# A change to a kernel

A Trainium2 kernel in Tile for eight cores. Each change is traced through the code before it is run; then its result is given, and at the end why.

## The inputs

From the reference program:

~~~python
D_MODEL = 1024
BATCH = 1
SEQ = 1024
DEPTH = 1
CTX_LEN = 256
GRID_W = 64
FOURIER_GROUPS = 4
FOURIER_GROUP_DIM = 128
FOURIER_WIDTH = FOURIER_GROUPS * FOURIER_GROUP_DIM
MLA_HEADS = 8
QK_NOPE_DIM = 64
QK_ROPE_DIM = 32
V_HEAD_DIM = 64
Q_LORA_RANK = 256
KV_LORA_RANK = 128
MIX_WIDTH = FOURIER_WIDTH + MLA_HEADS * V_HEAD_DIM
KV_COL = FOURIER_WIDTH + Q_LORA_RANK
IN_WIDTH = FOURIER_WIDTH + Q_LORA_RANK + KV_LORA_RANK + QK_ROPE_DIM
D_FF = -(-8 * D_MODEL // (3 * 256)) * 256
ROPE_BASE = 10000.0
NORM_EPS = 1e-6
Q_BLOCK = 128
kernel_name = "hybrid_fnet_mla_dit_block"
_drawn_inputs = setup_float32
def setup_float32(seed: int = 0) -> dict:
    key = jax.random.key(0)
    ks = jax.random.split(key, 20)
    f32 = jnp.float32
    def w(k, shape, fan_in):
        return jax.random.normal(k, shape, f32) * fan_in ** -0.5
    def gain(k, shape):
        return 1.0 + 0.1 * jax.random.normal(k, shape, f32)
    return {
        "x": jax.random.normal(ks[0], (BATCH, SEQ, D_MODEL), f32),
        "c": jax.random.normal(ks[1], (BATCH, D_MODEL), f32),
        "ctx": jax.random.normal(ks[2], (BATCH, CTX_LEN, D_MODEL), f32),
        "c_ctx": jax.random.normal(ks[3], (D_MODEL,), f32),
        "w_ada": w(ks[4], (DEPTH, D_MODEL, 6 * D_MODEL), D_MODEL),
        "b_ada": 0.02 * jax.random.normal(ks[5], (DEPTH, 6 * D_MODEL), f32),
        "g_pre_mix": gain(ks[6], (DEPTH, D_MODEL)),
        "g_post_mix": gain(ks[7], (DEPTH, D_MODEL)),
        "g_pre_ffn": gain(ks[8], (DEPTH, D_MODEL)),
        "g_post_ffn": gain(ks[9], (DEPTH, D_MODEL)),
        "w_in": w(ks[10], (DEPTH, D_MODEL, IN_WIDTH), D_MODEL),
        "g_q_a": gain(ks[11], (DEPTH, Q_LORA_RANK)),
        "w_q_b": w(ks[12], (DEPTH, Q_LORA_RANK, MLA_HEADS * (QK_NOPE_DIM + QK_ROPE_DIM)), Q_LORA_RANK),
        "g_kv_a": gain(ks[13], (DEPTH, KV_LORA_RANK)),
        "w_kv_b": w(ks[14], (DEPTH, KV_LORA_RANK, MLA_HEADS * (QK_NOPE_DIM + V_HEAD_DIM)), KV_LORA_RANK),
        "w_fourier": w(ks[15], (DEPTH, FOURIER_GROUPS, FOURIER_GROUP_DIM, FOURIER_GROUP_DIM), FOURIER_GROUP_DIM),
        "w_out": w(ks[16], (DEPTH, MIX_WIDTH, D_MODEL), MIX_WIDTH),
        "w_gate": w(ks[17], (DEPTH, D_MODEL, D_FF), D_MODEL),
        "w_up": w(ks[18], (DEPTH, D_MODEL, D_FF), D_MODEL),
        "w_down": w(ks[19], (DEPTH, D_FF, D_MODEL), D_FF),
    }
def setup_float32(seed=0):
    import zlib
    import numpy as np
    out = dict(_drawn_inputs(seed))
    spreads = {}
    factors = {'ctx': 4.186, 'g_q_a': 8.0}
    for name, (base, spread) in spreads.items():
        noise = np.random.default_rng([zlib.crc32(name.encode()), seed]).standard_normal(out[name].shape)
        drawn = base * np.exp(spread * noise) if base else spread * noise
        out[name] = __import__('jax').numpy.asarray(drawn.astype(out[name].dtype))
    for name, factor in factors.items():
        out[name] = (out[name] * factor).astype(out[name].dtype)
    return out
def setup_inputs():
    return {k: jnp.asarray(v).astype(jnp.bfloat16) for k, v in setup_float32(0).items()}
~~~

## The kernel

This version passes the check below.

~~~python
import math
from contextlib import ExitStack
import numpy as np
import ml_dtypes
import concourse.bass as bass
from concourse import mybir
from concourse.libnrt import PhysicalAddress, get_dma_mask_from_physical, logical_to_physical_core_id
BF = mybir.dt.bfloat16
F32 = mybir.dt.float32
ACT = mybir.ActivationFunctionType
ALU = mybir.AluOpType
AX = mybir.AxisListType
ALL = ("core_a", "core_b", "hbm")
RG = [list(range(8))]
EPS = 1e-6
T, D, F = 1024, 1024, 2816
KT = 8
NF = F // 256
def input_shard_spec():
    return {
        "x": (None, ALL, None),
        "c": (None, ALL),
        "c_ctx": (ALL,),
        "w_ada": (None, ALL, None),
        "ctx": (None, ALL, None),
        "w_kv_b": (None, None, ALL),
        "w_gate": (None, None, "hbm"),
        "w_up": (None, None, "hbm"),
        "w_down": (None, "hbm", None),
    }
def _tables():
    bf = ml_dtypes.bfloat16
    t = np.arange(T)
    ang = 2 * np.pi * ((t[:, None] * t[None, :]) % T) / T
    cs = np.cos(ang) / math.sqrt(T)
    sn = np.sin(ang) / math.sqrt(T)
    dft = np.zeros((8, 128, 4, 2, 2, 64), np.float32)
    for r in range(8):
        for k in range(4):
            for par in range(2):
                tau = slice(r * 128 + par, (r + 1) * 128, 2)
                dft[r, :, k, par, 0] = cs[k * 128:(k + 1) * 128, tau]
                dft[r, :, k, par, 1] = sn[k * 128:(k + 1) * 128, tau]
    c = np.arange(128)
    ac = 2 * np.pi * ((c[:, None] * c[None, :]) % 128) / 128
    cdft = np.concatenate([np.cos(ac), -np.sin(ac)], axis=1) / math.sqrt(128)
    half = 8
    inv = 10000.0 ** (-np.arange(half, dtype=np.float64) / half)
    row, col = t // 64, t % 64
    ar, acol = row[:, None] * inv[None], col[:, None] * inv[None]
    cos32 = np.concatenate([np.cos(ar), np.cos(ar), np.cos(acol), np.cos(acol)], 1)
    sin32 = np.concatenate([-np.sin(ar), np.sin(ar), -np.sin(acol), np.sin(acol)], 1)
    rope = np.concatenate([cos32, sin32], 1).reshape(8, 128, 64).astype(np.float32)
    ident = np.eye(128, dtype=np.float32)
    idd = np.zeros((128, 32), np.float32)
    idd[np.arange(64), np.arange(64) % 32] = 1.0
    consts = np.concatenate([ident, -ident, cdft, idd], axis=1)
    return (dft.reshape(8, 128, 1024).astype(bf), consts.astype(bf), rope)
def _phys(arm, r):
    return logical_to_physical_core_id(arm.logical - arm.logical % 8 + r, arm.node_id_4, trn_type="TRN2")
def _route(arm, r):
    ph = _phys(arm, r)
    pa = PhysicalAddress.from_phys(ph)
    return dict(pid=pa.pnc, routing_id=pa.rid, dma_engine_mask=get_dma_mask_from_physical(arm.pa.phys, ph))
def _engines(arm, src, dst):
    return bin(get_dma_mask_from_physical(_phys(arm, src), _phys(arm, dst))).count("1")
def kernel(tc, ins, outs):
    nc = tc.nc
    out = outs[0]
    V, S, G, P, SY = nc.vector, nc.scalar, nc.gpsimd, nc.tensor, nc.sync
    ET = mybir.EngineType
    dft_np, const_np, rope_np = _tables()
    dft_d = nc.inline_tensor(dft_np, name="dft_tab")
    const_d = nc.inline_tensor(const_np, name="const_tab")
    rope_d = nc.inline_tensor(rope_np, name="rope_tab")
    stack = ExitStack()
    sp = stack.enter_context(tc.sbuf_pool(name="sb", bufs=1))
    ps = stack.enter_context(tc.psum_pool(name="ps", bufs=1))
    def sb(shape, dt, name, **k):
        return sp.tile(shape, dt, name=name, **k)
    def psB(name, dt=F32):
        return ps.tile([128, 512 if dt == F32 else 1024], dt, name=name, tag="B", bufs=8)
    def flat(ap):
        return ap.rearrange("p a b -> p (a b)")
    cin = sb([128, 2], BF, "cin")
    rowsB = sb([59, 128], BF, "rowsB")
    rowsC = sb([24, 128], BF, "rowsC")
    consts = sb([128, 544], BF, "consts")
    ident, nident, cdft, idd = consts[:, 0:128], consts[:, 128:256], consts[:, 256:512], consts[0:64, 512:544]
    x_sb = sb([128, D], BF, "x_sb")
    ctx_sb = sb([64, D], BF, "ctx_sb")
    a1 = sb([128, 2048], BF, "a1", tag="tmp")
    a2 = sb([128, 4096], BF, "a2", tag="w8a")
    w_qkv = [sb([128, 4, 416], BF, f"w_qkv{i}") for i in range(2)]
    w_u = sb([128, KT, 512], BF, "w_u", tag="w8b")
    wq = sb([128, 2, 768], BF, "wq")
    wkv = sb([128, 128], BF, "wkv")
    rope = sb([128, 64], F32, "rope")
    dft = sb([128, 4, 256], BF, "dft")
    wf = sb([128, 4, 128], BF, "wf")
    wout = [sb([128, 4, D], BF, f"wout{i}") for i in range(2)]
    GCH = [(0, 4), (4, 4), (8, 3)]
    gate = [sb([128, KT, n * 128], BF, f"gate{f}") for f, n in GCH]
    up = [sb([128, KT, n * 128], BF, f"up{f}") for f, n in GCH]
    DCH = [(0, 4), (4, 4), (8, 3)]
    modall = sb([128, 9, 32], F32, "modall")
    kvT = sb([128, 8, 160], BF, "kvT")
    K = sb([128, 1280], BF, "K")
    Q = sb([128, T], BF, "Q")
    U = sb([128, 8, 512], BF, "U")
    m8 = sb([128, 9, 32], F32, "m8")
    attn = sb([128, 8, 64], BF, "attn")
    h2P = sb([128, KT, 128], BF, "h2P")
    yrecv = sb([128, D], BF, "yrecv")
    o_all = sb([128, 7, D], BF, "o_all")
    st = sb([128, 32], F32, "st")
    cols = sb([128, 83], F32, "cols")
    Vt = sb([128, 10, 65], BF, "Vt")
    mhalf = sb([128, 1], F32, "mhalf")
    phalf = sb([128, 1], F32, "phalf")
    wz = sb([128, 512], BF, "wz")
    ones = sb([128, 1], BF, "ones")
    V.memset(wz[:], 0.0)
    V.memset(st[:], 1.0)
    G.memset(mhalf[:], -0.5)
    G.memset(phalf[:], 0.5)
    G.memset(ones[:], 1.0)
    G.memset(Vt[:, :, 64:65], 1.0)
    G.memset(K[96:128, :], 0.0)
    G.memset(K[96:97, :], 1.0)
    G.memset(Q[96:128, :], 0.0)
    stack.enter_context(tc.manual_schedule(engines=None))
    w_ada, b_ada = ins["w_ada"], ins["b_ada"]
    wi = ins["w_in"][0].rearrange("(k p) c -> p k c", p=128)
    def rows(eng, dst, r0, n, src):
        eng.dma_start(out=dst[r0:r0 + n, :], in_=src.rearrange("(k p) -> k p", p=128))
    th = sb([128, 2], F32, "th")
    SY.dma_start(out=cin[:, 0:1], in_=ins["c"][0].rearrange("(p o) -> p o", o=1))
    S.dma_start(out=cin[:, 1:2], in_=ins["c_ctx"].rearrange("(p o) -> p o", o=1))
    SY.dma_start(out=a1[:], in_=w_ada[0, :, 0:2048])
    S.dma_start(out=x_sb[:], in_=ins["x"][0])
    S.activation(th[:], st[:, 30:32], ACT.Exp)
    rows(SY, rowsB, 0, 48, b_ada[0])
    rows(SY, rowsB, 48, 8, ins["g_pre_mix"][0])
    rows(SY, rowsB, 56, 1, ins["g_kv_a"][0])
    rows(SY, rowsB, 57, 2, ins["g_q_a"][0])
    SY.dma_start(out=ctx_sb[0:32, :], in_=ins["ctx"][0])
    G.dma_start(out=ctx_sb[32:64, :], in_=ins["ctx"][0])
    SY.dma_start(out=consts[:], in_=const_d[:, :])
    SY.dma_start(out=w_qkv[0][:, 0:2, :], in_=wi[:, 0:2, 512:928])
    cc_stack = ExitStack()
    cc = cc_stack.enter_context(tc.collective(
        replica_groups=RG,
        shared_outs=[modall[:, 0:8, :], kvT[:], K[64:96, :], Q[0:96, :], U[:], m8[:, 0:8, :], attn[:], h2P[:], yrecv[:], o_all[:]],
        sems=14))
    (s_mod, s_kv, s_q, s_u, s_m8, s_at, s_h2, s_y, *s_o) = cc.sems
    def warm(n):
        pw = psB("pw")
        for _ in range(n):
            P.matmul(pw[:], lhsT=wz[:, 0:128], rhs=wz[:], start=True, stop=True)
    xh = sb([128, D], BF, "xh", tag="xh")
    ch = sb([64, D], BF, "ch")
    warm(8)
    S.activation(th[:], cin[:], ACT.Exp, scale=-1.0)
    V.tensor_scalar(th[:], th[:], 1.0, None, ALU.add)
    hc = sb([128, 2], F32, "hc")
    V.reciprocal(hc[:], th[:])
    sil = sb([128, 2], BF, "sil")
    V.tensor_tensor(sil[:], hc[:], cin[:], ALU.mult)
    pm1 = psB("pm1")
    for j in range(16):
        P.matmul(pm1[:, j * 2:j * 2 + 2], lhsT=a1[:, j * 128:(j + 1) * 128], rhs=sil[:], start=True, stop=True)
    mod1 = sb([128, 32], F32, "mod1")
    V.tensor_copy(mod1[:], pm1[:, 0:32])
    S.copy(w_qkv[0][0:1, 2, 0:1], mod1[0:1, 0:1])
    i_mod = cc.remote_dma_broadcast_einops(modall[:, 0:8, :], mod1[:], remote_sem=s_mod, repeat="R p c -> S p R c")
    warm(4)
    prB = psB("prB", BF)
    P.transpose(prB[:, 0:59], rowsB[:], ident[0:59, 0:59])
    warm(4)
    V.tensor_tensor_reduce(out=xh[:, 0:512], in0=x_sb[:, 0:512], in1=x_sb[:, 0:512], scale=1.0 / D, scalar=EPS, op0=ALU.mult,
                           op1=ALU.add, accum_out=st[:, 0:1])
    S.activation(xh[:, 512:1024], x_sb[:, 512:1024], ACT.Square, scale=D ** -0.5, accum_out=st[:, 10:11])
    G.tensor_scalar(st[:, 0:1], st[:, 0:1], st[:, 10:11], None, ALU.add)
    G.tensor_tensor(st[:, 1:2], st[:, 0:1], mhalf[:], ALU.pow)
    V.tensor_copy(cols[:, 0:59], prB[:, 0:59])
    g_pre, g_kv, g_q = cols[:, 48:56], cols[:, 56:57], cols[:, 57:59]
    V.tensor_copy(modall[:, 8, :].rearrange("p (j c) -> p j c", c=2), cols[:, 0:16].unsqueeze(2).to_broadcast([128, 16, 2]))
    V.tensor_tensor_reduce(out=ch[:, 0:256], in0=ctx_sb[:, 0:256], in1=ctx_sb[:, 0:256], scale=1.0 / D, scalar=EPS, op0=ALU.mult,
                           op1=ALU.add, accum_out=st[0:64, 2:3])
    SY.dma_start(out=w_qkv[0][:, 2:4, :], in_=wi[:, 2:4, 512:928])
    for h in range(2):
        SY.dma_start(out=w_qkv[1][:, 2 * h:2 * h + 2, :], in_=wi[:, 4 + 2 * h:6 + 2 * h, 512:928])
    pid = SY.partition_id()
    SY.dma_start(out=rope[:], in_=rope_d[bass.ds(pid, 1), :, :].rearrange("o p c -> p (o c)"))
    SY.dma_start(out=wq[:], in_=ins["w_q_b"][0].rearrange("(k p) c -> p k c", p=128))
    SY.dma_start(out=wkv[:], in_=ins["w_kv_b"][0])
    for h in range(2):
        SY.dma_start(out=w_u[:, 4 * h:4 * h + 4, :], in_=wi[:, 4 * h:4 * h + 4, 0:512])
    SY.dma_start(out=a2[:, 0:1024], in_=w_ada[0, :, 2048:3072])
    rows(SY, rowsC, 0, 8, ins["g_pre_ffn"][0])
    rows(SY, rowsC, 8, 8, ins["g_post_mix"][0])
    rows(SY, rowsC, 16, 8, ins["g_post_ffn"][0])
    S.activation(ch[:, 256:1024], ctx_sb[:, 256:1024], ACT.Square, scale=D ** -0.5, accum_out=st[0:64, 11:12])
    G.tensor_scalar(st[0:64, 3:4], st[0:64, 2:3], st[0:64, 11:12], None, ALU.add)
    G.tensor_tensor(st[0:64, 3:4], st[0:64, 3:4], mhalf[0:64, :], ALU.pow)
    V.tensor_scalar(xh[:, 0:512], x_sb[:, 0:512], st[:, 1:2], None, ALU.mult)
    S.activation(xh[:, 512:1024], x_sb[:, 512:1024], ACT.Copy, scale=st[:, 1:2])
    xT = sb([128, KT, 128], BF, "xT", tag="xT")
    cT = sb([128, KT, 32], BF, "cT")
    pxt = [psB("pxt", BF) for _ in range(2)]
    for k in range(8):
        P.transpose(pxt[k // 4][:, (k % 4) * 128:(k % 4 + 1) * 128], xh[:, k * 128:(k + 1) * 128], ident)
    S.copy(flat(xT[:, 0:4, :]), pxt[0][:, 0:512])
    warm(1)
    cc.wait_inc(s_mod, i_mod, acquire=[modall[:, 0:8, :]])
    mods = sb([128, 16, 2], F32, "mods")
    V.tensor_reduce(flat(mods[:]), modall[:].rearrange("p r c -> p c r"), AX.X, ALU.add)
    Ac = sb([128, 8, 2], F32, "Ac")
    V.scalar_tensor_tensor(Ac[:], mods[:, 8:16, :], 1.0, g_pre.unsqueeze(2).to_broadcast([128, 8, 2]), ALU.add, ALU.mult)
    V.tensor_copy(flat(xT[:, 4:8, :]), pxt[1][:, 0:512])
    dc = sb([64, 32], BF, "dc")
    dcf = sb([64, 32], F32, "dcf")
    G.tensor_scalar(dcf[:], idd, st[0:64, 3:4], None, ALU.mult)
    G.tensor_copy(dc[:], dcf[:])
    G.tensor_tensor(dc[32:64, :], dcf[32:64, :], dc[32:64, :], ALU.subtract)
    hT = sb([128, KT, 128], BF, "hT", tag="hT")
    hcT = sb([128, KT, 32], BF, "hcT")
    hcf = sb([128, KT, 32], F32, "hcf")
    HORD = (3, 0, 4, 1, 5, 6, 2, 7)
    for k in HORD:
        if k < 3:
            S.activation(hT[:, k, :], xT[:, k, :], ACT.Identity, bias=mods[:, k, 0:1], scale=Ac[:, k, 0:1])
        else:
            V.tensor_scalar(hT[:, k, :], xT[:, k, :], Ac[:, k, 0:1], mods[:, k, 0:1], ALU.mult, ALU.add)
    pct, pkv, pkc, pqa = psB("pct"), psB("pkv"), psB("pkc"), [psB("pqa") for _ in range(2)]
    for n, k in enumerate(HORD):
        if n == 2:
            for k2 in range(KT):
                P.matmul(pct[:, k2 * 32:(k2 + 1) * 32], lhsT=ctx_sb[:, k2 * 128:(k2 + 1) * 128], rhs=dc[:], start=True, stop=True)
        w = w_qkv[k // 4][:, k % 4, :]
        P.matmul(pkv[:, 0:160], lhsT=hT[:, k, :], rhs=w[:, 256:416], start=(n == 0), stop=(n == 7))
        for c in range(2):
            P.matmul(pqa[c][:, 0:128], lhsT=w[:, c * 128:(c + 1) * 128], rhs=hT[:, k, :], start=(n == 0), stop=(n == 7))
    S.copy(flat(cT[:]), pct[:, 0:256])
    KS = [slice(4 * h, 4 * h + 4) for h in range(2)]
    for ks in KS:
        V.tensor_tensor(hcf[:, ks, :], cT[:, ks, :], Ac[:, ks, 1:2].to_broadcast([128, 4, 32]), ALU.mult)
    for ks in KS:
        V.tensor_tensor(hcT[:, ks, :], hcf[:, ks, :], mods[:, ks, 1:2].to_broadcast([128, 4, 32]), ALU.add)
    for k in range(8):
        P.matmul(pkc[0:32, 0:160], lhsT=hcT[:, k, :], rhs=w_qkv[k // 4][:, k % 4, 256:416], start=(k == 0), stop=(k == KT - 1))
    kvn = sb([128, 160], BF, "kvn")
    kvc = sb([32, 160], BF, "kvc")
    qaT = sb([128, 2, 128], BF, "qaT")
    sqq = sb([128, 2, 128], BF, "sqq")
    jq = sb([128, 512], F32, "jq", tag="jq")
    S.activation(jq[:, 0:128], pkv[:, 0:128], ACT.Square, scale=128 ** -0.5, accum_out=st[:, 4:5])
    V.tensor_scalar(qaT[:, 0, :], pqa[0][:, 0:128], g_q[:, 0:1], None, ALU.mult)
    V.tensor_scalar(qaT[:, 1, :], pqa[1][:, 0:128], g_q[:, 1:2], None, ALU.mult)
    S.activation(sqq[:, 0, :], pqa[0][:, 0:128], ACT.Square)
    S.activation(sqq[:, 1, :], pqa[1][:, 0:128], ACT.Square)
    S.activation(jq[0:32, 128:256], pkc[0:32, 0:128], ACT.Square, scale=128 ** -0.5, accum_out=st[0:32, 5:6])
    S.copy(kvc[:, 128:160], pkc[0:32, 128:160])
    G.tensor_scalar(st[:, 6:7], st[:, 4:5], EPS, None, ALU.add)
    G.tensor_tensor(st[:, 6:7], st[:, 6:7], mhalf[:], ALU.pow)
    cosb, sinb = rope[:, 0:32], rope[:, 32:64]
    t1 = sb([128, 32], F32, "t1")
    t2 = sb([128, 2, 2, 8], F32, "t2")
    kr4 = pkv[:, 128:160].rearrange("p (a h e) -> p a h e", a=2, h=2)
    sn4 = sinb.rearrange("p (a h e) -> p a h e", a=2, h=2)
    V.tensor_tensor(t1[:], pkv[:, 128:160], cosb, ALU.mult)
    V.tensor_tensor(t2[:, :, 0, :], kr4[:, :, 1, :], sn4[:, :, 0, :], ALU.mult)
    V.tensor_tensor(t2[:, :, 1, :], kr4[:, :, 0, :], sn4[:, :, 1, :], ALU.mult)
    V.tensor_tensor(kvn[:, 128:160], t1[:], t2[:].rearrange("p a h e -> p (a h e)"), ALU.add)
    S.activation(kvn[:, 0:128], pkv[:, 0:128], ACT.Copy, scale=st[:, 6:7])
    mine_kv = sb([128, 160], BF, "mine_kv")
    mine_kr = sb([96, 160], BF, "mine_kr")
    wq3 = wq[:].rearrange("p k (h c) -> p k h c", c=96)
    pqr, pss, pt, ptr, pqn = psB("pqr"), psB("pss"), psB("pt", BF), psB("ptr", BF), psB("pqn")
    for k in range(2):
        P.matmul(pqr[:, 0:256], lhsT=qaT[:, k, :], rhs=wq3[:, k, :, 64:96], start=(k == 0), stop=(k == 1))
    for c in range(2):
        P.matmul(pss[:, 0:1], lhsT=sqq[:, c, :], rhs=ones[:], start=(c == 0), stop=(c == 1))
    P.transpose(ptr[64:96, 0:128], kvn[:, 128:160], ident)
    P.transpose(ptr[64:96, 128:160], kvc[:, 128:160], ident[0:32, 0:32])
    S.copy(mine_kr[64:96, :], ptr[64:96, 0:160])
    V.tensor_scalar(st[0:32, 7:8], st[0:32, 5:6], EPS, None, ALU.add)
    V.tensor_scalar(st[:, 8:9], pss[:, 0:1], 1.0 / 256, EPS, ALU.mult, ALU.add)
    G.tensor_tensor(st[:, 7:9], st[:, 7:9], mhalf[:].to_broadcast([128, 2]), ALU.pow)
    S.activation(kvc[:, 0:128], pkc[0:32, 0:128], ACT.Copy, scale=st[0:32, 7:8])
    for k in range(2):
        P.matmul(pqn[:], lhsT=qaT[:, k, :], rhs=wq3[:, k, :, 0:64], start=(k == 0), stop=(k == 1))
    P.transpose(pt[:, 0:128], kvn[:, 0:128], ident)
    P.transpose(pt[:, 128:160], kvc[:, 0:128], ident[0:32, 0:32])
    qs = sb([128, 8, 96], BF, "qs")
    qt1 = sb([128, 8, 32], F32, "qt1")
    qt2 = sb([128, 8, 2, 2, 8], F32, "qt2")
    qs1 = sb([128, 8, 32], F32, "qs1")
    rq = st[:, 8:9]
    pr3 = pqr[:, 0:256].rearrange("p (h c) -> p h c", c=32)
    V.tensor_tensor(qt1[:], pr3, rope[:, 0:32].unsqueeze(1).to_broadcast([128, 8, 32]), ALU.mult)
    sn5 = rope[:, 32:64].rearrange("p (a b e) -> p a b e", a=2, b=2)
    q5 = pr3.rearrange("p h (a b e) -> p h a b e", a=2, b=2)
    for b in range(2):
        V.tensor_tensor(qt2[:, :, :, b, :], q5[:, :, :, 1 - b, :],
                        sn5[:, :, b, :].unsqueeze(1).to_broadcast([128, 8, 2, 8]), ALU.mult)
    V.tensor_tensor(qs1[:], qt1[:], qt2[:].rearrange("p h a b e -> p h (a b e)"), ALU.add)
    V.tensor_scalar(qs[:, :, 64:96], qs1[:], rq, None, ALU.mult)
    V.tensor_scalar(mine_kv[:], pt[:, 0:160], g_kv, None, ALU.mult)
    S.activation(qs[:, :, 0:64], pqn[:].rearrange("p (h c) -> p h c", c=64), ACT.Copy, scale=rq)
    i_kv = cc.remote_dma_broadcast_einops(K[64:96, :].rearrange("p (r c) -> p r c", r=8), mine_kr[64:96, :],
                                          remote_sem=s_kv, repeat="R p c -> S p R c")
    i_kv += cc.remote_dma_broadcast_einops(kvT[:], mine_kv[:], remote_sem=s_kv, repeat="R p c -> S p R c")
    pu = psB("pu")
    def u_mm(ks):
        for k in ks:
            P.matmul(pu[:], lhsT=hT[:, k, :], rhs=w_u[:, k, :], start=(k == 0), stop=(k == KT - 1))
    u_mm(range(2))
    mine_q = sb([96, 8, 128], BF, "mine_q")
    for h0, nh, eng in ((0, 3, V.tensor_copy), (3, 3, S.copy), (6, 2, V.tensor_copy)):
        pqt = psB("pqt", BF)
        for h in range(nh):
            P.transpose(pqt[0:96, h * 128:(h + 1) * 128], qs[:, h0 + h, :], ident)
        eng(flat(mine_q[:, h0:h0 + nh, :]), pqt[0:96, 0:nh * 128])
    u_mm(range(2, 6))
    i_q = cc.remote_dma_broadcast_einops(Q[0:96, :].rearrange("p (r c) -> p r c", r=8), mine_q[:],
                                         remote_sem=s_q, rearrange="R p S c -> S p R c")
    wo = ins["w_out"][0].rearrange("(k p) c -> p k c", p=128)
    wg = ins["w_gate"][0].rearrange("(k p) c -> p k c", p=128)
    wu = ins["w_up"][0].rearrange("(k p) c -> p k c", p=128)
    wd = ins["w_down"][0].rearrange("(k p) c -> p k c", p=128)
    def load_gu(i):
        f, n = GCH[i]
        SY.dma_start(out=gate[i][:], in_=wg[:, :, f * 128:(f + n) * 128])
        SY.dma_start(out=up[i][:], in_=wu[:, :, f * 128:(f + n) * 128])
    G.tensor_copy(wf[0:1, 0, 0:1], mine_q[0:1, 7, 0:1])
    G.tensor_copy(m8[:, 8, :], cols[:, 16:48])
    G.tensor_scalar(m8[:, 8, 16:24], m8[:, 8, 16:24], 1.0, None, ALU.add)
    SY.dma_start(out=wf[:], in_=ins["w_fourier"][0].rearrange("g c d -> c g d"))
    SY.dma_start(out=a2[:, 1024:4096], in_=w_ada[0, :, 3072:6144])
    cc.wait_inc(s_kv, i_kv, acquire=[kvT[:], K[64:96, :]])
    kflat = flat(kvT[:])
    pk0, pka, pkb, pkc2 = psB("pk0"), psB("pka"), psB("pkb"), psB("pkc2")
    for pk_, o, n in ((pk0, 0, 64), (pka, 64, 448), (pkb, 512, 512), (pkc2, 1024, 256)):
        P.matmul(pk_[0:64, 0:n], lhsT=wkv[:, 0:64], rhs=kflat[:, o:o + n], start=True, stop=True)
    V.tensor_copy(K[0:64, 0:64], pk0[0:64, 0:64])
    V.tensor_copy(K[0:64, 64:512], pka[0:64, 0:448])
    S.copy(K[0:64, 512:1024], pkb[0:64, :])
    S.copy(K[0:64, 1024:1280], pkc2[0:64, 0:256])
    mdft = sb([128, 4, 256], BF, "mdft")
    fA = sb([128, 4, 256], BF, "fA")
    mixT = sb([128, KT, 128], BF, "mixT")
    f_evac = []
    def f_weights(g2):
        pmc = psB("pmc")[:, 0:512]
        for gg in range(2):
            for q in range(2):
                P.matmul(pmc[:, gg * 256 + q * 128:gg * 256 + (q + 1) * 128], lhsT=cdft[:, q * 128:(q + 1) * 128],
                         rhs=wf[:, g2 * 2 + gg, :], start=True, stop=True)
        f_evac.append((mdft[:, g2 * 2:g2 * 2 + 2, :], pmc))
    pfs = {}
    fs = sb([128, 2, 4, 512], BF, "fs", tag="w8b")
    def f_fold(par, r):
        V.tensor_tensor(fs[:, par, r, :], U[:, r, :], U[:, r + 4, :], (ALU.add, ALU.subtract)[par])
    def f_copy(g):
        V.tensor_copy(fA[:, g, :].rearrange("p (q i par) -> p par q i", q=2, par=2),
                      pfs[g][:, 0:256].rearrange("p (par q i) -> p par q i", q=2, par=2))
    def f_time(g):
        pfs[g] = psB("pf")
        for par in range(2):
            for r in range(4):
                P.matmul(pfs[g][:, par * 128:(par + 1) * 128], lhsT=fs[:, par, r, g * 128:(g + 1) * 128],
                         rhs=dft[:, r, par * 128:(par + 1) * 128], start=(r == 0), stop=(r == 3))
    def f_chan(h):
        pf2 = psB("pf2")
        for g in range(2 * h, 2 * h + 2):
            for q in range(2):
                P.matmul(pf2[:, (g % 2) * 128:(g % 2 + 1) * 128], lhsT=mdft[:, g, q * 128:(q + 1) * 128],
                         rhs=fA[:, g, q * 128:(q + 1) * 128], start=(q == 0), stop=(q == 1))
        (S.copy, V.tensor_copy)[h](flat(mixT[:, 2 * h:2 * h + 2, :]), pf2[:, 0:256])
    cc.wait_inc(s_q, i_q, acquire=[Q[0:96, :]])
    sc = (64 + 32) ** -0.5
    mxb = sb([128, 8], BF, "mxb")
    rec = sb([128, 8], F32, "rec")
    mine_at = sb([128, 8, 64], BF, "mine_at")
    SHIFT, SAFE, NQ = 72.0, 146.0, T
    ksq = sb([96, 1280], BF, "ksq")
    qsq = sb([96, T], BF, "qsq")
    G.tensor_tensor(ksq[:], K[0:96, :], K[0:96, :], ALU.mult)
    psubs = []
    def sub_mm(g):
        psub = psB("psub")
        psubs.append(psub)
        for i in range(4):
            P.matmul(psub[:, i * 64:(i + 1) * 64], lhsT=Q[:, (4 * g + i) * 128:(4 * g + i + 1) * 128], rhs=K[:, 0:64],
                     start=True, stop=True)
    def sub_max(g):
        V.tensor_reduce(mxb[:, 4 * g:4 * g + 4], psubs[g][:, 0:256].rearrange("p (t c) -> p t c", t=4), AX.X, ALU.max)
    def sub_row(g):
        for h in range(2):
            pmr = psB("pmr")
            for i in range(2):
                t = 4 * g + 2 * h + i
                P.matmul(pmr[96:128, i * 128:(i + 1) * 128], lhsT=mxb[:, t:t + 1].to_broadcast([128, 32]), rhs=nident,
                         start=True, stop=True, tile_position=(0, 96))
            o = g * 512 + h * 256
            if h or g:
                V.tensor_scalar(Q[96:128, o:o + 256], pmr[96:128, 0:256], -SHIFT / sc, None, ALU.add)
            else:
                S.activation(Q[96:128, o:o + 256], pmr[96:128, 0:256], ACT.Copy, bias=-SHIFT / sc)
    Gm = sb([128, D], BF, "Gm")
    Gf = sb([128, D], BF, "Gf")
    HS = [slice(n * 512, (n + 1) * 512) for n in range(2)]
    def g_mm(i, n):
        pg = psB("pg")
        for b in range(4):
            j = i * 4 + n * 4 + b
            P.matmul(pg[:, b * 128:(b + 1) * 128], lhsT=gcol[:, j:j + 1].to_broadcast([128, 128]), rhs=ident, start=True, stop=True)
        return pg
    fpos, fpes = {}, {}
    def fast_st(g, j):
        pst = psB("pst")
        P.matmul(pst[:], lhsT=K[:, j * 128:(j + 1) * 128], rhs=Q[:, g * 512:(g + 1) * 512], start=True, stop=True)
        pe = sb([128, 512], BF, "pexp", bufs=6)
        S.activation(pe[:], pst[:], ACT.Exp, scale=sc)
        fpes[(g, j)] = pe
    def fast_pv(g, j):
        if j == 0:
            fpos[g] = psB("po")
        for i in range(4):
            P.matmul(fpos[g][:, i * 65:(i + 1) * 65], lhsT=fpes[(g, j)][:, i * 128:(i + 1) * 128], rhs=Vt[:, j, :],
                     start=(j == 0 and i == 0), stop=(j == 9), skip_group_check=True)
    def fast_finish(g):
        po3 = fpos[g][:, 0:260].rearrange("p (h c) -> p h c", c=65)
        V.reciprocal(rec[:, 4 * g:4 * g + 4], po3[:, :, 64])
        V.tensor_tensor(mine_at[:, 4 * g:4 * g + 4, :], po3[:, :, 0:64],
                        rec[:, 4 * g:4 * g + 4].unsqueeze(2).to_broadcast([128, 4, 64]), ALU.mult)
    def fast(g, seq):
        for it in seq.split():
            (fast_st if it[0] == "J" else fast_pv)(g, int(it[1]))
    for g in range(2):
        sub_mm(g)
    sub_max(0)
    pv = [psB("pv0"), psB("pv1")]
    for j in range(10):
        P.matmul(pv[j // 8][:, (j % 8) * 64:(j % 8 + 1) * 64], lhsT=kflat[:, j * 128:(j + 1) * 128], rhs=wkv[:, 64:128],
                 start=(j % 8 == 0), stop=True, skip_group_check=True)
    sub_row(0)
    u_mm(range(6, 8))
    S.copy(Vt[:, 0:8, 0:64], pv[0][:].rearrange("p (j c) -> p j c", c=64))
    S.copy(Vt[:, 8:10, 0:64], pv[1][:, 0:128].rearrange("p (j c) -> p j c", c=64))
    misc = psB("misc")
    pn, pk, pc = misc[:, 0:24], misc[:, 128:256], misc[:, 64:65]
    mod2 = sb([128, 32], F32, "mod2")
    def pm2_part(i):
        for j in range(8 * i, 8 * i + 8):
            P.matmul(misc[:, 32 + j:33 + j], lhsT=a2[:, j * 128:(j + 1) * 128], rhs=sil[:, 0:1], start=True, stop=True)
    pm2_part(0)
    fast(0, "J0 J1")
    mine_u = sb([128, 512], BF, "mine_u")
    V.tensor_copy(mine_u[:], pu[:])
    i_u = cc.remote_dma_broadcast_einops(U[:], mine_u[:], remote_sem=s_u, repeat="R p c -> S p R c")
    sub_max(1)
    G.tensor_copy(dft[0:1, 0, 0:1], mine_u[0:1, 0:1])
    SY.dma_start(out=dft[:], in_=dft_d[bass.ds(pid, 1), :, :].rearrange("o p (k c) -> p (o k) c", c=256))
    SY.dma_start(out=wout[0][:], in_=wo[:, 0:4, :])
    G.tensor_tensor(qsq[:], Q[0:96, :], Q[0:96, :], ALU.mult)
    for h in range(2):
        f_weights(h)
    for h in range(2):
        V.tensor_copy(flat(f_evac[h][0]), f_evac[h][1])
    fast(0, "J2 J3 P0 J4 P1 J5 P2 J6 P3")
    sub_row(1)
    fast(0, "J7 P4")
    pm2_part(1)
    fast(0, "J8 P5")
    pm2_part(2)
    fast(0, "J9 P6")
    pm2_part(3)
    fast(1, "J0")
    fast(0, "P7")
    V.tensor_copy(mod2[:], misc[:, 32:64])
    i_m8 = cc.remote_dma_broadcast_einops(m8[:, 0:8, :], mod2[:], remote_sem=s_m8, repeat="R p c -> S p R c")
    G.tensor_copy(wout[1][0:1, 0, 0:1], mod2[0:1, 0:1])
    SY.dma_start(out=wout[1][:], in_=wo[:, 4:8, :])
    kx = sb([128, 1], BF, "kx")
    kmax = sb([128, 1], F32, "kmax")
    w1 = sb([128, 8], F32, "w1")
    w2 = sb([128, 8], F32, "w2")
    okb = sb([128, 2, 8], F32, "okb")
    cnt = sb([128, 1], F32, "cnt")
    cntb = sb([128, 1], BF, "cntb")
    flag = sb([1, 1], mybir.dt.int32, "flag")
    cc.wait_inc(s_u, i_u, acquire=[U[:]])
    for i in range(4):
        f_fold(i % 2, i // 2)
    fast(1, "J1")
    fast(0, "P8")
    for j in range(10):
        P.matmul(pn[:, j:j + 1], lhsT=ksq[:, j * 128:(j + 1) * 128], rhs=ones[0:96, :], start=True, stop=True)
    V.tensor_reduce(kmax[:], pn[:, 0:10], AX.X, ALU.max)
    V.tensor_scalar(kx[:], kmax[:], 1.02, None, ALU.mult)
    V.tensor_scalar(w1[:], mxb[:], SAFE / sc, None, ALU.add)
    V.tensor_tensor(w2[:], w1[:], w1[:], ALU.mult)
    V.tensor_scalar(okb[:, 0, :], w1[:], 0.0, None, ALU.is_ge)
    fast(1, "J2")
    fast(0, "P9")
    prC = psB("prC", BF)
    P.transpose(prC[:, 0:24], rowsC[:], ident[0:24, 0:24])
    V.tensor_copy(cols[:, 59:83], prC[:, 0:24])
    g_pf, g_pm, g_po = (cols[:, 59 + 8 * i:67 + 8 * i] for i in range(3))
    fast_finish(0)
    fast(1, "J3 P0")
    for t in range(8):
        P.matmul(pn[:, 16 + t:17 + t], lhsT=qsq[:, t * 128:(t + 1) * 128], rhs=ones[0:96, :], start=True, stop=True)
    fast(1, "J4 P1")
    P.matmul(pk, lhsT=kx[:].to_broadcast([128, 128]), rhs=ident, start=True, stop=True)
    V.tensor_reduce(kmax[:], pk, AX.X, ALU.max)
    V.tensor_scalar(w1[:], pn[:, 16:24], kmax[:], None, ALU.mult)
    V.tensor_tensor(okb[:, 1, :], w1[:], w2[:], ALU.is_le)
    V.tensor_tensor(w1[:], okb[:, 0, :], okb[:, 1, :], ALU.mult)
    V.tensor_reduce(cnt[:], w1[:], AX.X, ALU.add)
    V.tensor_copy(cntb[:], cnt[:])
    fast(1, "J5 P2")
    cc.wait_inc(s_m8, i_m8, acquire=[m8[:, 0:8, :]])
    mods2 = sb([128, 32], F32, "mods2")
    V.tensor_reduce(mods2[:], m8[:].rearrange("p r c -> p c r"), AX.X, ALU.add)
    gcol = sb([128, 16], BF, "gcol")
    G.tensor_tensor(gcol[:, 0:8], mods2[:, 0:8], g_pm, ALU.mult)
    G.tensor_tensor(gcol[:, 8:16], mods2[:, 24:32], g_po, ALU.mult)
    Bf = mods2[:, 8:16]
    Af = sb([128, 8], F32, "Af")
    G.tensor_tensor(Af[:], mods2[:, 16:24], g_pf, ALU.mult)
    for i in range(4, 6):
        f_fold(i % 2, i // 2)
    fast(1, "J6 P3 J7 P4 J8 P5")
    P.matmul(pc[0:1, :], lhsT=cntb[:], rhs=ones[:], start=True, stop=True)
    V.tensor_copy(flag[:], pc[0:1, :])
    for i in range(6, 8):
        f_fold(i % 2, i // 2)
    fast(1, "J9 P6 P7")
    pgm = [g_mm(0, 0)]
    fast(1, "P8")
    pgm.append(g_mm(0, 1))
    fast(1, "P9")
    fast_finish(1)
    for n in range(2):
        S.copy(Gm[:, HS[n]], pgm[n][:])
    okv = nc.values_load(flag[0:1, 0:1], min_val=0, max_val=1024)
    for g in range(4):
        f_time(g)
    with tc.If(okv < NQ):
        mxs = sb([128, 2, 3], F32, "mxs")
        fb = [psB("fb") for _ in range(4)]
        with tc.For_i(0, 4) as g:
            qg = bass.ds(g * 256, 256)
            for t in range(2):
                qq = Q[0:96, bass.ds(g * 256 + t * 128, 128)]
                for i, (o, n) in enumerate(((0, 512), (512, 512), (1024, 256))):
                    P.matmul(fb[i][:, 0:n], lhsT=qq, rhs=K[0:96, o:o + n], start=True, stop=True)
                    V.tensor_reduce(mxs[:, t, i:i + 1], fb[i][:, 0:n], AX.X, ALU.max)
            V.tensor_reduce(mxb[:, 0:2], mxs[:], AX.X, ALU.max)
            for t in range(2):
                P.matmul(fb[2][96:128, t * 128:(t + 1) * 128], lhsT=mxb[:, t:t + 1].to_broadcast([128, 32]), rhs=nident,
                         start=True, stop=True, tile_position=(0, 96))
            S.copy(Q[96:128, qg], fb[2][96:128, 0:256])
            for j in range(10):
                P.matmul(fb[j % 2][:, 0:256], lhsT=K[:, j * 128:(j + 1) * 128], rhs=Q[:, qg], start=True, stop=True)
                pe = sb([128, 512], BF, "pexp", bufs=6)
                S.activation(pe[:, 0:256], fb[j % 2][:, 0:256], ACT.Exp, scale=sc)
                for i in range(2):
                    P.matmul(fb[3][:, i * 65:(i + 1) * 65], lhsT=pe[:, i * 128:(i + 1) * 128], rhs=Vt[:, j, :],
                             start=(j == 0 and i == 0), stop=(j == 9), skip_group_check=True)
            po3 = fb[3][:, 0:130].rearrange("p (h c) -> p h c", c=65)
            V.reciprocal(rec[:, 0:2], po3[:, :, 64])
            V.tensor_tensor(mine_at[:, bass.ds(g * 2, 2), :], po3[:, :, 0:64],
                            rec[:, 0:2].unsqueeze(2).to_broadcast([128, 2, 64]), ALU.mult)
    i_at = cc.remote_dma_broadcast_einops(attn[:], mine_at[:], remote_sem=s_at, rearrange="R p S c -> S p R c")
    S.copy(gate[0][0:1, 0, 0:1], mine_at[0:1, 7, 0:1])
    for i in (0, 1):
        load_gu(i)
    for g in range(4):
        f_copy(g)
    f_chan(0)
    cc.wait_inc(s_at, i_at, acquire=[attn[:]])
    for h in range(2):
        pat = psB("pat", BF)
        for i in range(2):
            P.transpose(pat[:, i * 128:(i + 1) * 128], flat(attn[:, 4 * h + 2 * i:4 * h + 2 * i + 2, :]), ident)
        V.tensor_copy(flat(mixT[:, 4 + 2 * h:6 + 2 * h, :]), pat[:, 0:256])
    f_chan(1)
    x1 = sb([128, D], F32, "x1")
    ygb = sb([128, 2 * D], BF, "ygb", tag="tmp")
    xh2 = sb([128, D], BF, "xh2", tag="xh")
    jk = sb([128, 512], F32, "jk", tag="jq")
    jq2 = sb([128, 544], BF, "jq2", tag="z")
    sm = sb([128, 20], F32, "sm")
    YS = [slice(a, b) for a, b in ((0, 320), (320, 640), (640, 896), (896, 1024))]
    ss, ca, sh, wc, qv, rm, fl = (sm[:, i:i + 1] for i in range(12, 19))
    def sc_(i):
        return sm[:, i:i + 1]
    for n in range(4):
        w = YS[n].stop - YS[n].start
        py = psB("py")[:, 0:w]
        for k in (4, 5, 6, 7, 0, 1, 2, 3):
            P.matmul(py, lhsT=mixT[:, k, :], rhs=wout[k // 4][:, k % 4, YS[n]], start=(k == 4), stop=(k == 3))
        def yg_sq(m):
            wm = YS[m].stop - YS[m].start
            S.activation(jq2[:, 0:wm], ygb[:, YS[m]], ACT.Square, scale=D ** -0.5, accum_out=sc_(4 + m))
        def yg_x(m):
            V.tensor_tensor_reduce(out=xh2[:, YS[m]], in0=ygb[:, YS[m]], in1=x_sb[:, YS[m]], scale=2.0 / D,
                                   scalar=sc_(7 + m) if m else 0.0, op0=ALU.mult, op1=ALU.add, accum_out=sc_(8 + m))
        def y_sq():
            S.activation(jk[:, 0:w], py, ACT.Square, scale=D ** -0.5, accum_out=sc_(n))
        if n > 1:
            y_sq()
        V.tensor_tensor(ygb[:, YS[n]], py, Gm[:, YS[n]], ALU.mult)
        if n < 2:
            y_sq()
            yg_x(n)
        if n == 0:
            yg_sq(0)
        if n == 1:
            G.tensor_scalar(ss, sc_(0), EPS, sc_(1), ALU.add, ALU.add)
            V.tensor_tensor_reduce(out=xh2[:, 320:480], in0=ygb[:, 320:480], in1=ygb[:, 320:480], scale=1.0 / D, scalar=sc_(4),
                                   op0=ALU.mult, op1=ALU.add, accum_out=sc_(5))
        if n > 1:
            G.tensor_scalar(ss, sc_(n), ss, None, ALU.add)
    V.tensor_tensor_reduce(out=xh2[:, 640:1024], in0=ygb[:, 640:1024], in1=x_sb[:, 640:1024], scale=2.0 / D, scalar=sc_(9),
                           op0=ALU.mult, op1=ALU.add, accum_out=sc_(11))
    V.tensor_tensor_reduce(out=xh2[:, 896:1024], in0=ygb[:, 896:1024], in1=ygb[:, 896:1024], scale=1.0 / D, scalar=sc_(5),
                           op0=ALU.mult, op1=ALU.add, accum_out=ca)
    S.activation(jq2[:, 0:416], ygb[:, 480:896], ACT.Square, scale=D ** -0.5, accum_out=sc_(6))
    S.activation(wc, ss, ACT.Identity, scale=st[:, 0:1], bias=sc_(6))
    S.activation(fl, ss, ACT.Copy, scale=EPS)
    G.tensor_tensor(sh, ss, phalf[:], ALU.pow)
    G.tensor_scalar(qv, sh, sc_(11), wc, ALU.mult, ALU.add)
    G.tensor_scalar(qv, qv, ca, fl, ALU.add, ALU.max)
    G.tensor_tensor(qv, qv, mhalf[:], ALU.pow)
    G.tensor_tensor(rm, ss, mhalf[:], ALU.pow)
    warm(4)
    pgf = [g_mm(2, 0), g_mm(2, 1)]
    warm(5)
    xy = sb([128, D], BF, "xy", tag="xh")
    for a, b in ((0, 512), (512, 768)):
        V.scalar_tensor_tensor(xy[:, a:b], x_sb[:, a:b], sh, ygb[:, a:b], ALU.mult, ALU.add)
    dsh = sb([128, 128], F32, "dsh", tag="z")
    V.tensor_scalar(dsh[:], ident, sh, None, ALU.mult)
    dyx, dy = sb([128, 128], BF, "dyx"), sb([128, 128], BF, "dy")
    V.tensor_scalar(dy[:], ident, qv, None, ALU.mult)
    S.activation(dyx[:], dsh[:], ACT.Copy, scale=qv)
    h2T = sb([128, KT, 128], BF, "h2T", tag="hT")
    KORD = (0, 2, 1, 3, 4, 5, 6, 7)
    for b in range(4):
        px2 = psB("px2")
        for n in range(2):
            k = 2 * b + n
            ck = slice(k * 128, (k + 1) * 128)
            terms = ((xy, dy),) if k < 6 else ((ygb, dy), (x_sb, dyx))
            for i, (a, d) in enumerate(terms):
                P.matmul(px2[:, n * 128:(n + 1) * 128], lhsT=a[:, ck], rhs=d[:], start=(i == 0), stop=(i == len(terms) - 1))
        for n in range(2):
            k = 2 * b + n
            src = px2[:, n * 128:(n + 1) * 128]
            if k in (2, 3, 6):
                S.activation(h2T[:, k, :], src, ACT.Identity, bias=Bf[:, k:k + 1], scale=Af[:, k:k + 1])
            else:
                V.tensor_scalar(h2T[:, k, :], src, Af[:, k:k + 1], Bf[:, k:k + 1], ALU.mult, ALU.add)
    V.tensor_copy(Gf[:, HS[0]], pgf[0][:])
    S.copy(Gf[:, HS[1]], pgf[1][:])
    for n in range(2):
        V.scalar_tensor_tensor(x1[:, HS[n]], ygb[:, HS[n]], rm, x_sb[:, HS[n]], ALU.mult, ALU.add)
    for arm in tc.SwitchCoreId([ET.Pool], n=128):
        cc.remote_dma(h2P[:], h2T[:], remote_sem=s_h2, **_route(arm, (arm.logical % 8) ^ 1))
    cc.wait_inc(s_h2, 16, acquire=[h2P[:]])
    down = [sb([128, n, D], BF, f"down{f}", tag=tg) for (f, n), tg in zip(DCH, ("w8a", "w8b", "w6"))]
    S.copy(gate[2][0:1, 0, 0:1], h2T[0:1, 7, 0:1])
    load_gu(2)
    for i, (f, n) in enumerate(DCH):
        SY.dma_start(out=down[i][:], in_=wd[:, f:f + n, :])
    hm = sb([128, 2, NF, 128], BF, "hm")
    def gu(t, f0, n):
        src = (h2T, h2P)[t]
        pg_, pu_ = psB("pg_"), psB("pu_")
        for dst, w in ((pg_, gate), (pu_, up)):
            for i in range(n):
                f = f0 + i
                for k in KORD:
                    P.matmul(dst[:, i * 128:(i + 1) * 128], lhsT=w[f // 4][:, k, (f % 4) * 128:(f % 4 + 1) * 128],
                             rhs=src[:, k, :], start=(k == 0), stop=(k == 7))
        gu_out(t, f0, n, pg_, pu_)
    def gu_out(t, f0, n, pg_, pu_):
        sg = sb([128, 512], F32, "sg", bufs=2)
        S.activation(sg[:, 0:n * 128], pg_[:, 0:n * 128], ACT.Silu)
        V.tensor_tensor(flat(hm[:, t, f0:f0 + n, :]), sg[:, 0:n * 128], pu_[:, 0:n * 128], ALU.mult)
    pg0, pu0 = psB("pg0"), psB("pu0")
    for n, k in enumerate(KORD):
        for dst, w in ((pg0, gate), (pu0, up)):
            for i in range(4):
                P.matmul(dst[:, i * 128:(i + 1) * 128], lhsT=w[0][:, k, i * 128:(i + 1) * 128], rhs=h2T[:, k, :],
                         start=(n == 0 and i == 0), stop=(n == 7), skip_group_check=True)
    gu_out(0, 0, 4, pg0, pu0)
    gu(1, 0, 4)
    gu(1, 4, 4)
    gu(1, 8, 3)
    gu(0, 4, 4)
    def dn(t, py_, n):
        for f in range(NF):
            P.matmul(py_[:, 0:512], lhsT=hm[:, t, f, :], rhs=down[f // 4][:, f % 4, HS[n]],
                     start=(f == 0), stop=(f == NF - 1 and t == 1))
    ysend = sb([128, D], BF, "ysend", tag="xT")
    for n in range(2):
        pyp = psB("pyp")
        dn(1, pyp, n)
        (V.tensor_copy, S.copy)[n](ysend[:, HS[n]], pyp[:, 0:512])
    gu(0, 8, 3)
    for arm in tc.SwitchCoreId([ET.Pool], n=128):
        cc.remote_dma(yrecv[:], ysend[:], remote_sem=s_y, **_route(arm, (arm.logical % 8) ^ 1))
    cc.wait_inc(s_y, 16, acquire=[yrecv[:]])
    yg2 = sb([128, D], F32, "yg2", tag="tmp")
    rf = st[:, 26:27]
    py2 = [psB("py2") for _ in range(4)]
    def dn_own(n, w):
        for f in range(NF):
            P.matmul(py2[n][:, 0:w.stop - w.start], lhsT=hm[:, 0, f, :], rhs=down[f // 4][:, f % 4, w], start=(f == 0), stop=(f == NF - 1 and n < 2))
        if n == 2:
            P.matmul(py2[n][:, 0:w.stop - w.start], lhsT=ident, rhs=yrecv[:, w], start=False, stop=True)
    def f_sq(n, w):
        c = w.stop - w.start
        S.activation(jk[:, 0:c], py2[n][:, 0:c], ACT.Square, scale=D ** -0.5, accum_out=st[:, 24 + 2 * n:25 + 2 * n])
    def f_gain(n, w):
        V.tensor_tensor(yg2[:, w], py2[n][:, 0:w.stop - w.start], Gf[:, w], ALU.mult)
    FW = [slice(0, 512), slice(512, 832), slice(832, 1024)]
    z = sb([128, 512], F32, "z")
    for n in range(2):
        w = FW[n]
        c = w.stop - w.start
        dn_own(n, w)
        V.tensor_tensor(z[:, 0:c], py2[n][:, 0:c], yrecv[:, w], ALU.add)
        S.activation(jk[:, 0:c], z[:, 0:c], ACT.Square, scale=D ** -0.5, accum_out=st[:, 24 + 2 * n:25 + 2 * n])
        V.tensor_tensor(yg2[:, w], z[:, 0:c], Gf[:, w], ALU.mult)
    G.tensor_scalar(rf, st[:, 26:27], EPS, st[:, 24:25], ALU.add, ALU.add)
    dn_own(2, FW[2])
    f_sq(2, FW[2])
    f_gain(2, FW[2])
    G.tensor_scalar(rf, st[:, 28:29], rf, None, ALU.add)
    G.tensor_tensor(rf, rf, mhalf[:], ALU.pow)
    OW = [slice(0, 256), slice(256, 1024)]
    o_sb = [sb([128, w.stop - w.start], BF, f"o_sb{n}") for n, w in enumerate(OW)]
    groups = (((1, 2, 3), (4, 5, 6, 7)), ((1, 2, 4), (3, 5), (6,), (7,)))
    osems = (s_o[0:2], s_o[2:6])
    for n, w in enumerate(OW):
        V.scalar_tensor_tensor(o_sb[n][:], yg2[:, w], rf, x1[:, w], ALU.mult, ALU.add)
    o3 = out[0].rearrange("(r p) f -> p r f", p=128)
    for arm in tc.SwitchCoreId([ET.Pool, ET.SP], n=128):
        me = arm.logical % 8
        for n, hs in enumerate(OW):
            if me:
                (sem,) = [q for q, g in zip(osems[n], groups[n]) if me in g]
                cc.remote_dma(o_all[:, me - 1, hs], o_sb[n][:], remote_sem=sem, **_route(arm, 0))
            else:
                SY.dma_start(out=out[0, 0:128, hs], in_=o_sb[n][:])
        if me == 0:
            for n, hs in enumerate(OW):
                for sem, g in zip(osems[n], groups[n]):
                    cc.wait_inc(sem, sum(_engines(arm, r, 0) for r in g), acquire=[o_all[:, r - 1, hs] for r in g])
                    runs = []
                    for r in g:
                        if runs and runs[-1][1] == r:
                            runs[-1][1] = r + 1
                        else:
                            runs.append([r, r + 1])
                    for a, b in runs:
                        SY.dma_start(out=o3[:, a:b, hs], in_=o_all[:, a - 1:b - 1, hs])
    cc_stack.close()
    stack.close()
~~~

## The check

Each version is built for the chip and then run in the instruction-level simulator with its race detector on. The run must end, and the outputs must be finite and agree with the reference within bounds. A version can fail by a data race, a semaphore race, a deadlock, NaN or inf, wrong values, a read of memory that it has not written, or a refusal by the build. The simulator fills memory that was never written with NaN and refuses most reads of bytes that still belong to an earlier tile. Tile gives a tile its slot at its first write; tiles of one tag take their slots in the order in which the code first writes them, while other ready work may be reordered; a deadlock over slots is found when the kernel is built.

## Change 1, to the kernel above

~~~diff
--- before.py
+++ after.py
@@ -627,12 +627,12 @@
                                    op0=ALU.mult, op1=ALU.add, accum_out=sc_(5))
         if n > 1:
             G.tensor_scalar(ss, sc_(n), ss, None, ALU.add)
+    S.activation(jq2[:, 0:416], ygb[:, 480:896], ACT.Square, scale=D ** -0.5, accum_out=sc_(6))
+    S.activation(wc, ss, ACT.Identity, scale=st[:, 0:1], bias=sc_(5))
     V.tensor_tensor_reduce(out=xh2[:, 640:1024], in0=ygb[:, 640:1024], in1=x_sb[:, 640:1024], scale=2.0 / D, scalar=sc_(9),
                            op0=ALU.mult, op1=ALU.add, accum_out=sc_(11))
-    V.tensor_tensor_reduce(out=xh2[:, 896:1024], in0=ygb[:, 896:1024], in1=ygb[:, 896:1024], scale=1.0 / D, scalar=sc_(5),
+    V.tensor_tensor_reduce(out=xh2[:, 896:1024], in0=ygb[:, 896:1024], in1=ygb[:, 896:1024], scale=1.0 / D, scalar=sc_(6),
                            op0=ALU.mult, op1=ALU.add, accum_out=ca)
-    S.activation(jq2[:, 0:416], ygb[:, 480:896], ACT.Square, scale=D ** -0.5, accum_out=sc_(6))
-    S.activation(wc, ss, ACT.Identity, scale=st[:, 0:1], bias=sc_(6))
     S.activation(fl, ss, ACT.Copy, scale=EPS)
     G.tensor_tensor(sh, ss, phalf[:], ALU.pow)
     G.tensor_scalar(qv, sh, sc_(11), wc, ALU.mult, ALU.add)
@@ -642,13 +642,13 @@
     warm(4)
     pgf = [g_mm(2, 0), g_mm(2, 1)]
     warm(5)
-    xy = sb([128, D], BF, "xy", tag="xh")
+    xy = sb([128, D], BF, "xy", tag="sg", bufs=2)
     for a, b in ((0, 512), (512, 768)):
         V.scalar_tensor_tensor(xy[:, a:b], x_sb[:, a:b], sh, ygb[:, a:b], ALU.mult, ALU.add)
     dsh = sb([128, 128], F32, "dsh", tag="z")
-    V.tensor_scalar(dsh[:], ident, sh, None, ALU.mult)
     dyx, dy = sb([128, 128], BF, "dyx"), sb([128, 128], BF, "dy")
     V.tensor_scalar(dy[:], ident, qv, None, ALU.mult)
+    V.tensor_scalar(dsh[:], ident, sh, None, ALU.mult)
     S.activation(dyx[:], dsh[:], ACT.Copy, scale=qv)
     h2T = sb([128, KT, 128], BF, "h2T", tag="hT")
     KORD = (0, 2, 1, 3, 4, 5, 6, 7)
~~~

### Trace

1. The hunks, in order.
 - Hunk 1a: the ScalarE Square over `ygb[:, 480:896]` (writes `jq2`, tag `z`, accumulates into `sc_(6)`) and the `wc` activation move ahead of two VectorE reductions. The bias of `wc` becomes `sc_(5)`.
 - Hunk 1b: the reduction over `ygb[:, 896:1024]` takes `sc_(6)` as its start scalar instead of `sc_(5)`; its output is still `ca`.
 - Hunk 2a: `xy` moves from tag `xh` (one slot) to tag `sg` with `bufs=2`.
 - Hunk 2b: on VectorE, `dsh` (tag `z`) is now written after `dy`.

2. Does every square still enter the sum exactly once?
 - `yg_sq(0)` puts columns 0:320 in `sc_(4)`.
 - At n=1 the VectorE reduction over 320:480 starts from `sc_(4)` and writes `sc_(5)`, covering 0:480.
 - The moved Square puts 480:896 in `sc_(6)`.
 - Before: `wc` = ss·st0 + `sc_(6)`, `ca` = `sc_(5)` + squares of 896:1024. After: `wc` = ss·st0 + `sc_(5)`, `ca` = `sc_(6)` + squares of 896:1024.
 - `G.tensor_scalar(qv, sh, sc_(11), wc, ...)` and `G.tensor_scalar(qv, qv, ca, fl, ALU.add, ALU.max)` add both, so the total covers 0:1024 in either version. Only fp32 rounding order changes.

3. Do the columns of `sm` collide? Columns 0 to 3 hold the `y_sq` results, 4 to 6 the squares, 8, 9 and 11 the cross terms. `ss, ca, sh, wc, qv, rm, fl` take 12 to 18. Nothing else writes 5 or 6 between producer and new reader, so the swapped reads find the intended values.

4. Who writes the moved operands before their reads?
 - Square reads `ygb[:, 480:896]`: columns 480:640 come from the n=1 multiply, 640:896 from n=2. Both precede it in the code.
 - `wc` reads `ss`, last updated at n=3 by `G.tensor_scalar(ss, sc_(3), ss, None, ALU.add)`, also earlier; `st[:, 0:1]` dates from the first norm.
 - `sc_(5)` is now read by ScalarE after a VectorE write, and `sc_(6)` by VectorE after a ScalarE write. Is either crossing unordered? These are ordinary tile accesses, for which Tile generates the semaphores; the kept read of `sc_(4)` by VectorE after `yg_sq(0)` on ScalarE is the same kind of crossing. Each gets a dependency edge.

5. Could the new crossings form a wait cycle? ScalarE runs y_sq(2), y_sq(3), Square, `wc`, `fl`. VectorE runs the ygb multiplies, the 640:1024 reduction, then `ca`.
 - `ca` waits for Square. Square waits only for multiplies placed before both reductions.
 - `wc` waits for `ss` on GpSimd, which waits for `sc_(3)`, produced earlier on ScalarE, and for `sc_(5)`, written at n=1.
 - GpSimd's `qv` waits for `wc`, `sc_(11)` and `ca`, and none of those waits for `qv`. Every edge points backward in program order, so no cycle arises.

6. `xy` under tag `sg`: sizes and slots.
 - `xy` is 1024 × 2 = 2048 bytes per partition; `sg` is 512 × 4 = 2048. Both calls say `bufs=2`, and `xh` keeps its slot for `xh` and `xh2`. There is no growth.
 - First writes on the tag: `xy` takes one slot; the first `sg`, from `gu_out(0, 0, 4, ...)`, takes the other; the second, in `gu(1, 0, 4)`, needs `xy` or the first `sg` freed.
 - The readers of `xy` are the `px2` matmuls for k<6, all before any `gu`. They need `dy` and the slots of tag B, not `sg`. The first `sg` is freed by its multiply into `hm`.
 - A middle `sg` (fourth) and the last (sixth, `gu(0, 8, 3)`) rotate behind similar multiplies. No first write waits on something later.

7. Is unwritten `xy` read? It is written at 0:512 and 512:768. The matmul terms use `xy` only for k<6, so the last read is 640:768. k=6 and 7 use `ygb` and `x_sb`. The unwritten remainder of the slot is untouched.

8. `dsh` after `dy`. `dy` needs `qv`; `dsh` needs `sh` and the `z` slot, held by `jq2` until the moved Square finishes. That Square now ends earlier. `dyx` reads `dsh` and `qv` on ScalarE, and still follows both in code. VectorE waiting on `qv` first does not block GpSimd, because `ca` was issued before `dy`. The later `z` tile is first written long after `dyx`.

9. Operand legality: the scalar and bias operands are `[128, 1]` fp32 in SBUF starting at partition 0, and `ident` and `xy` also start there, so the Trainium skill's hang between Vector inputs in different quadrants does not apply.

10. Weighing: no fault was found. The riskiest new access is VectorE's read of `sc_(6)` for `ca`, closed by the Square with `accum_out=sc_(6)` now standing before it. The forecast is a pass.

Verdict before the run: it passes the check (chance of passing: 95 in 100).

### Result

The version passed the check.

## Why change 1 passed

A near version read memory that it had not written, or went out of bounds:

~~~text
concourse.bass_interp.WorkerFailure: Worker process crashed during simulation: 1 (exit code 1), 2 (exit code 1), 3 (exit code 1), 4 (exit code 1), 5 (exit code 1), 6 (exit code 1), 7 (exit code 1), 8 (exit code 1)
Worker 1 raised RuntimeError: Attempt to read data for sbuf tensor sm_953 (id: 136) accessed memory that's uninitialized
(The other workers' errors are in this exception's `raised`, and on stderr.)
~~~

From that version to this one:

~~~diff
--- before.py
+++ after.py
@@ -628,10 +628,10 @@
         if n > 1:
             G.tensor_scalar(ss, sc_(n), ss, None, ALU.add)
+    S.activation(jq2[:, 0:416], ygb[:, 480:896], ACT.Square, scale=D ** -0.5, accum_out=sc_(6))
+    S.activation(wc, ss, ACT.Identity, scale=st[:, 0:1], bias=sc_(5))
     V.tensor_tensor_reduce(out=xh2[:, 640:1024], in0=ygb[:, 640:1024], in1=x_sb[:, 640:1024], scale=2.0 / D, scalar=sc_(9),
                            op0=ALU.mult, op1=ALU.add, accum_out=sc_(11))
     V.tensor_tensor_reduce(out=xh2[:, 896:1024], in0=ygb[:, 896:1024], in1=ygb[:, 896:1024], scale=1.0 / D, scalar=sc_(6),
                            op0=ALU.mult, op1=ALU.add, accum_out=ca)
-    S.activation(jq2[:, 0:416], ygb[:, 480:896], ACT.Square, scale=D ** -0.5, accum_out=sc_(6))
-    S.activation(wc, ss, ACT.Identity, scale=st[:, 0:1], bias=sc_(5))
     S.activation(fl, ss, ACT.Copy, scale=EPS)
     G.tensor_tensor(sh, ss, phalf[:], ALU.pow)
~~~

The easiest place to break is the swap of partial sums. The `ca` reduction now starts from `scalar=sc_(6)`, and the only writer of that column of `sm` is the ScalarE Square over `ygb[:, 480:896]` with `accum_out=sc_(6)`. Tile derives a read-after-write dependency from the order of the code, so the Square must stand before the reduction; here it does. The Square itself needs only `ygb` columns already written at n=1 and n=2, so it can run first.

The near version had the same `scalar=sc_(6)` and `bias=sc_(5)` but kept the Square after both VectorE reductions. Its `ca` read a column no earlier line had written, and the simulator, which the check says fails such reads, reported uninitialized data in `sm_953`. The message names the tensor only; column 6 follows from the code, since this move is the only difference and every other column of `sm` that is read is written by an earlier line.

The sum stays whole: `sc_(5)` covers columns 0:480 and enters through `wc`; `sc_(6)` covers 480:896 and, with 896:1024, enters through `ca`. The second risk, `xy` under tag `sg`, does not come true because `xy` and `sg` are each 2048 bytes per partition with `bufs=2`, and the matmuls that read `xy` (k<6) precede every `sg` write.

On a chip. No chip run of this version is shown, and a pass in the simulator leaves that open.

The trace in hindsight. The forecast was right. Step 4 decided it: the Square that writes `sc_(6)` precedes the new reader. Step 2's accounting closes the value risk, and steps 6 and 7 the slot risk. Step 8 is false in "That Square now ends earlier": on ScalarE the order is still Square, `wc`, `fl`, and the Square's inputs and the `jq2` reuse are unchanged, so the edit gives it no earlier end. The new fact is that `ca` waits for it. The conclusion for `dsh` does not depend on this. The pass settles the wait-cycle doubt of step 5 and the slot doubt of step 6 in the build and simulator.

To carry over. When partial accumulators are swapped between chained reductions, check for each new scalar or bias operand that the instruction whose `accum_out` fills that column stands earlier in the code, and that every column range is still counted once.
